# A change to a kernel

A Trainium2 kernel in raw Bass. Each change is traced through the code before it is run; then its result is given, and at the end why.

## The inputs

From the reference program:

~~~python
D_MODEL = 2048
BATCH = 1
SEQ = 256
DEPTH = 1
SSM_WIDTH = D_MODEL // 2
SSM_GROUP = 16
SSM_GROUPS = SSM_WIDTH // SSM_GROUP
SSM_STATE = 64
ATTN_WIDTH = D_MODEL - SSM_WIDTH
HEAD_DIM = 128
N_HEADS = ATTN_WIDTH // HEAD_DIM
DILATED_BRANCHES = ((128, 1), (512, 4), (2048, 16))
FFN_HIDDEN = ((8 * D_MODEL + 3 * 256 - 1) // (3 * 256)) * 256
IN_PROJ_WIDTH = SSM_WIDTH + 3 * ATTN_WIDTH
N_MOD = 6
DT_MIN = 1e-3
DT_MAX = 1e-1
NORM_EPS = 1e-6
MASK_VALUE = -1e30
DEPTH_2 = 2
GRID_W = 64
CTX_LEN = 256
ROPE_THETA = 10000.0
Q_BLOCK = 128
LN_EPS = 1e-6
RMS_EPS = 1e-6
A_HEADS = 8
A_Q_LORA = 768
A_KV_LORA = 512
A_NOPE = 128
A_ROPE = 64
A_V = 128
A_SCALE = (A_NOPE + A_ROPE) ** -0.5
B_HEADS = 8
B_KV_HEADS = 2
B_GROUP = B_HEADS // B_KV_HEADS
B_HEAD_DIM = 128
B_SCALE = B_HEAD_DIM ** -0.5
A_WIDTH = A_HEADS * A_V
B_WIDTH = B_HEADS * B_HEAD_DIM
ATTN_WIDTH_2 = A_WIDTH + B_WIDTH
C_EXPAND = 2
C_WIDTH = C_EXPAND * D_MODEL
C_GROUPS = 16
N_EVEN = (DEPTH_2 + 1) // 2
def setup_inputs(seed=0):
    out = dict(first_inputs(seed))
    for name, value in second_inputs(seed + 1).items():
        if name != "x":
            out[name + "_2"] = value
    return out
def setup_inputs(seed=0):
    import zlib
    import numpy as np
    out = dict(_drawn_inputs(seed))
    spreads = {}
    factors = {'norm1_w': 8.0,
     'ssm_a_re': 64.0,
     'ssm_a_im': 64.0,
     'ssm_log_dt': 64.0,
     'ssm_b_re': 64.0,
     'ssm_b_im': 64.0,
     'ssm_c_re': 64.0,
     'ssm_c_im': 64.0,
     'q_norm_w': 8.0,
     'k_norm_w': 8.0,
     'norm2_w': 8.0,
     'ctx_2': 8.0,
     'c_ctx_2': 5.682,
     'ada_b_2': 8.0,
     'ln_b_2': 4.135,
     'w_in_attn_2': 3.416,
     'wq_b_2': 8.0,
     'q_lora_norm_2': 8.0,
     'kv_lora_norm_2': 8.0,
     'wkv_b_2': 5.081,
     'q_norm_b_2': 24.734,
     'k_norm_b_2': 26.119,
     'w_out_attn_2': 3.517}
    for name, (base, spread) in spreads.items():
        noise = np.random.default_rng([zlib.crc32(name.encode()), seed]).standard_normal(out[name].shape)
        drawn = base * np.exp(spread * noise) if base else spread * noise
        out[name] = __import__('jax').numpy.asarray(drawn.astype(out[name].dtype))
    for name, factor in factors.items():
        out[name] = (out[name] * factor).astype(out[name].dtype)
    return out
~~~

## The kernel

This version passes the check below. Parts that the changes do not touch are left out, as marked.

~~~python
from contextlib import ExitStack
import numpy as np
import concourse.bass as bass
from concourse import mybir
P = 128
D = 2048
S = 256
TT = S // P
KT = D // P
CW = 512
F32 = mybir.dt.float32
F32R = mybir.dt.float32r
# ... lines 13 to 18 left out
HEADS, HD = 8, 128
# ... lines 20 to 29 left out
UPC = KT // 2
U_IN = 0
U_GLU = U_IN + 8 * UPC
U_OUT = U_GLU + 8
U_FFN = U_OUT + 4 * UPC
# ... lines 35 to 41 left out
for _n, _w in (("c", 16), ("c2", 16), ("cctx", 16), ("n1", 16), ("n2", 16), ("bada", 96), ("bada2", 96), ("qn", 1),
               ("kn", 1), ("ssmd", 8), ("ql", 6), ("kvl", 4), ("are", 32), ("aim", 32), ("ldt", 32), ("slope", 8)):
    COLS[_n] = slice(_o, _o + _w)
# ... lines 45 to 65 left out
def program(nc, dram, out):
# ... lines 67 to 87 left out
    hh = sb(ctx, "hh", [P, KT, S], F32R)
    hl = sb(ctx, "hl", [P, KT, S], F32R)
# ... lines 90 to 104 left out
    psum = ctx.enter_context(nc.psum_tensor("psum", [P, 8, CW], F32))
# ... lines 106 to 115 left out
    proj = sb(m, "proj", [P, TT, 4096])
# ... lines 117 to 120 left out
    row1 = proj[:, 1, 1024:3072]
# ... lines 122 to 129 left out
    def w_rows(w, kt, kn):
        return w.rearrange("(k p) n -> p k n", p=P)[:, kt:kt + kn]
    def load(sp, u, src, w=CW, per=0, i=None):
        kn = src.shape[1]
        if i is not None or u >= RING:
            sp.wait_ge(s_lo, at(u - RING + 1, per, i))
        sp.dma_start(raw[:, u % RING, 0:kn, 0:w], src).then_inc(s_raw[u % RING], 16)
    def high(act, u, w=CW, kn=2, per=0, i=None):
        act.wait_ge(s_raw[u % RING], 16 * (u // RING + 1) + (16 if u >= U_AIN + UPC else 0))
        if i is not None or u >= SPLITS:
            act.wait_ge(s_mm, at(u - SPLITS + 1, per, i))
        nc.scalar.copy(whi[:, u % SPLITS, 0:kn, 0:w], raw[:, u % RING, 0:kn, 0:w]).then_inc(s_hi, 1)
    def low(dve, u, w=CW, kn=2, per=0, i=None):
        dve.wait_ge(s_hi, at(u + 1, per, i))
        if i is not None or u >= SPLITS:
            dve.wait_ge(s_mm, at(u - SPLITS + 1, per, i))
        nc.vector.tensor_tensor(wlo[:, u % SPLITS, 0:kn, 0:w], raw[:, u % RING, 0:kn, 0:w],
                                whi[:, u % SPLITS, 0:kn, 0:w].bitcast(F32), ALU.subtract).then_inc(s_lo, 1)
    def multiply(pe, u, tiles, kt, last_kt, w=CW, kn=2, per=0, i=None, first_kt=0):
        pe.wait_ge(s_lo, at(u + 1, per, i))
        for k in range(kn):
            for ah, al, t, bank in tiles:
                o = psum[:, bank, 0:w]
                a = slice(t * P, t * P + P)
# ... lines 154 to 158 left out
    def multiply_turned(pe, u, kt, bank):
        pe.wait_ge(s_lo, u + 1)
        for k in range(2):
            for f in range(4):
                o = psum[:, bank + f // 2, f % 2 * S:(f % 2 + 1) * S]
                h, lw = (w[:, u % SPLITS, k, f * P:(f + 1) * P] for w in (whi, wlo))
                nc.tensor.matmul(o, h, hh[:, kt + k], start=(kt + k == 0 and f % 2 == 0), stop=False)
                nc.tensor.matmul(o, lw, hh[:, kt + k], start=False, stop=False)
                ins = nc.tensor.matmul(o, h, hl[:, kt + k], start=False, stop=(kt + k == KT - 1 and f % 2 == 1))
        ins.then_inc(s_mm, 1)
    def lat(b0):
        return [(hh, hl, t, b0 + t) for t in range(TT)]
# ... lines 171 to 186 left out
    def slots_sp(sp, m0, m1):
        for m in range(m0, m1):
            pair, kt = PE_PAIRS[m // 16], m % 16
            w, c = (dram["w_ada"][0], pair) if pair < 12 else (dram["ada_w_2"][0], pair - 12)
            t, landed, _, used = slot(m)
            if used:
                sp.wait_ge(s_aused, used)
            sp.dma_start(t, w[kt * P:(kt + 1) * P, c * 1024:(c + 1) * 1024]).then_inc(landed, 16)
    def rounds_pe(pe, r0, r1):
        for r in range(r0, r1):
# ... lines 197 to 210 left out
            for half in range(2):
                for e in range(2):
                    kt, g = (2 * r + e) % 16, 2 * half + e
                    ins = nc.tensor.matmul(psum[32 * g:32 * g + 32, SET_BANKS[st][0]],
                                           condz[:, vectors - 1, kt, 3 - pi:35 - pi],
                                           slot(2 * r + e)[0][:, half * CW:(half + 1) * CW], start=(pi == 0 and kt < 2),
# ... lines 217 to 225 left out
    def set_turn_pe(pe, st):
# ... lines 227 to 233 left out
        for half in range(2):
            for j in range(4):
                ins = nc.tensor.matmul(o[:, 4 * half + j], arow[:, j * P:(j + 1) * P], sel[:, half, 0:n],
# ... lines 237 to 248 left out
    def ada_src(q):
        if q < 24:
            w, c = dram["w_ada"][0], q
        elif q < 36:
            w, c = dram["ada_w_2"][0], q - 24
        else:
            w, c = dram["ada_w_2"][1], q - 36
# ... lines 256 to 302 left out
    def norm_rest_dve(dve, ch, k, src, xn, rms, beside=None):
# ... lines 304 to 318 left out
        for cs in (slice(0, CW), slice(CW, D)):
            for t in range(TT):
                if rms:
                    ins = nc.vector.tensor_scalar(xn[:, t, cs], src[:, t, cs], rstd[:, t], None, ALU.mult)
                else:
                    ins = nc.vector.tensor_scalar(xn[:, t, cs], src[:, t, cs], mv[:, t, 0:1], rstd[:, t],
                                                  ALU.subtract, ALU.mult)
# ... lines 326 to 357 left out
    def turn_pool(pool, k, h32, oh, ol):
        for r in range(8):
            pool.wait_ge(s_hh, 8 * k + r + 1)
            nc.gpsimd.tensor_tensor(ol[:, 2 * r:2 * r + 2], h32[:, r % 2], oh[:, 2 * r:2 * r + 2].bitcast(F32),
                                    ALU.subtract).then_inc(s_hl, 1)
# ... lines 363 to 373 left out
    def gate_pe(pe, k, diag, bank=6, r0=0, r1=4):
# ... lines 375 to 380 left out
    def gate_act(act, k, row, bank=6, r0=0, r1=4):
# ... lines 382 to 402 left out
    yT = bt_x[:].rearrange("p g n -> p (g n)").rearrange("p (f s) -> p f s", f=8)
# ... lines 404 to 410 left out
    junk = xf[:, 1024:2048]
# ... lines 412 to 419 left out
    s_y, s_yd, s_yv, s_yg, s_yh, s_yl = (sem(n) for n in ("y_summed", "y_skip", "y_skipped", "y_gelu", "y_high", "y_low"))
    s_stg, s_qkt, s_qkT, s_sc, s_mx, s_ex, s_pr, s_pt, s_pT, s_pv, s_ya = (sem("a1_" + n) for n in (
# ... lines 422 to 424 left out
    s_sg, s_gt, s_gy, s_gh, s_gl = (sem("glu_" + n) for n in ("sigmoid", "turned", "y", "high", "low"))
# ... lines 426 to 434 left out
    def ssm_params_dve(dve, ch):
# ... lines 436 to 446 left out
        ch(V.tensor_scalar(kk, kk, MAGIC, None, ALU.subtract))
# ... lines 448 to 460 left out
        ch(V.tensor_scalar(nr, ar, 1.0, None, ALU.subtract))
# ... lines 462 to 471 left out
        tt(zi, t0, t1, ALU.subtract)
# ... lines 473 to 478 left out
        tt(bbar[:, 0], bbar[:, 0], btmp, ALU.subtract)
# ... lines 480 to 482 left out
        def double(pw, n):
# ... lines 484 to 489 left out
            tt(pw[:, 0, :, n:2 * n], ta, tb, ALU.subtract)
# ... lines 491 to 504 left out
    def windows_dve(dve, ch):
        V = nc.vector
        for h in range(2):
            gs = slice(16 * h, 16 * h + 16)
            br, bi = W[:, 0, gs, 3], W[:, 1, gs, 3]
            for i in range(3):
                ar, ai = (apow[:, q, gs, 2 - i:3 - i].broadcast_to([P, 16, 2 * GCH]) for q in range(2))
                for q, (u, v, op) in enumerate(((br, bi, ALU.subtract), (bi, br, ALU.add))):
# ... lines 513 to 518 left out
    def reads_dve(dve, ch):
# ... lines 520 to 522 left out
        for b in range(2):
            g = slice(16 * b, 16 * b + 16)
# ... lines 525 to 534 left out
            V.tensor_tensor(ct[b][:, 1], ct[b][:, 1], ctmp, ALU.subtract).then_inc(s_ct, 1)
# ... lines 536 to 544 left out
    def bt4(pair, ri):
        n = 2 * (pair % 16) + ri
        if pair < 16:
            return proj[:, n // 16, 1024 + P * (n % 16):1024 + P * (n % 16) + P]
        if n < 16:
            return proj[:, n // 8, 3072 + P * (n % 8):3072 + P * (n % 8) + P]
        return bt_x[:, n - 16]
    def bt4_group(g):
        n = 4 * (g % 8)
        if g < 8:
            return proj[:, n // 16, 1024 + P * (n % 16):1024 + P * (n % 16) + CW]
        if n < 16:
            return proj[:, n // 8, 3072 + P * (n % 8):3072 + P * (n % 8) + CW]
# ... lines 558 to 594 left out
    def u4(b):
        return proj[:, :, CW * b:CW * b + CW].rearrange("p t (g m) -> p t g m", m=64)
    def u_turn_pe(pe, b):
# ... lines 598 to 602 left out
        for f in range(4):
            for t in range(TT):
                ft = 4 * b + f
                ins = nc.tensor.transpose(psum[:, 4 + f // 2, (f % 2) * S + t * P:(f % 2) * S + t * P + P],
                                          proj[:, t, ft * P:(ft + 1) * P], ident[:])
# ... lines 608 to 635 left out
    def scan(pool, ch, b):
        h = hs[:, b]
        hv = h.rearrange("p r g (c j) -> p r g c j", j=8)
        g = slice(16 * b, 16 * b + 16)
# ... lines 640 to 663 left out
        for ro, pi, ei, op in ((0, 0, 0, ALU.add), (0, 1, 1, ALU.subtract), (1, 0, 1, ALU.add), (1, 1, 0, ALU.add)):
# ... lines 665 to 672 left out
    def y_pe(pe, b):
# ... lines 674 to 684 left out
        ins.then_inc(s_y, 1)
    def y_dve(dve, b):
        dve.wait_ge(s_y, b + 1)
# ... lines 688 to 692 left out
        nc.vector.tensor_tensor(v, v, psum[:, 4:6].rearrange("p t (g m) -> p t g m", m=64), ALU.add).then_inc(s_yv, 1)
    def y_act(act, b, j0):
        act.wait_ge(s_yv, b + 1)
        for j in (j0, j0 + 1):
            for pp in range(4):
                o = yT[32 * pp:32 * pp + 32, 4 * b:4 * b + 4].rearrange("p (t f) (m j) -> p t f m j", t=2, j=4)[:, :, :, :, j]
                ins = nc.scalar.activation(o, u4(b)[32 * j:32 * j + 32, :, pp::4], ACT.Gelu_apprx_tanh)
        ins.then_inc(s_yg, 1)
    def y_high(act, q):
        if q == 0:
            act.wait_ge(s_mm, U_GLU)
        act.wait_ge(s_yg, 2 * (q // 2) + 2)
        nc.scalar.copy(hh[:, 2 * q:2 * q + 2], yT[:, 2 * q:2 * q + 2]).then_inc(s_yh, 1)
    def y_low(dve, q):
        dve.wait_ge(s_yh, q + 1)
        nc.vector.tensor_tensor(hl[:, 2 * q:2 * q + 2], yT[:, 2 * q:2 * q + 2], hh[:, 2 * q:2 * q + 2].bitcast(F32),
                                ALU.subtract).then_inc(s_yl, 1)
    def a1_square_act(act, qq, half):
        act.wait_ge(s_inev, 3 * half + qq + 3)
        if qq + 2 * half:
            act.wait_ge(s_sqr, qq + 2 * half)
# ... lines 714 to 720 stand in the diff
        dve.wait_ge(s_sqr, 2 * half + 2)
        v = msq[:].rearrange("p t (q h) -> p t q h", q=2)[:, :, :, 4 * half:4 * half + 4]
        nc.vector.tensor_scalar(v, v, 1.0 / HD, RMS_EPS, ALU.mult, ALU.add).then_inc(s_ms, 1)
    def a1_norms_pool(pool, half):
        pool.wait_ge(s_ms, half + 1)
        e = mhalf[:].rearrange("p (t q h) -> p t q h", t=TT, q=2)[:, :, :, 0:4]
        v, r = (a[:].rearrange("p t (q h) -> p t q h", q=2)[:, :, :, 4 * half:4 * half + 4] for a in (msq, rqk))
        nc.gpsimd.tensor_tensor(r, v, e, ALU.pow).then_inc(s_rq, 1)
    qk = proj[:, :, 1024:3072].rearrange("p t (q n) -> p t q n", q=2)
    def a1_stage_act(act, h):
        act.wait_ge(s_rq, h // 4 + 1)
        if h == 0:
            act.wait_ge(s_y, 1)
        else:
            act.wait_ge(s_qkt, h)
        for t in range(TT):
            for qq in range(2):
                ins = nc.scalar.activation(staged[:, t, qq], qk[:, t, qq, h * HD:(h + 1) * HD], ACT.Copy,
                                           scale=rqk[:, t, 8 * qq + h:8 * qq + h + 1])
        ins.then_inc(s_stg, 1)
    def a1_turn_pe(pe, h, i=None):
        pe.wait_ge(s_stg, at(h + 1, 1, i))
        if h == 0:
            pe.wait_ge(s_inev, 4)
        if i is not None or h >= 1:
            pe.wait_ge(s_qkT, at(h, 1, i))
        for qq in range(2):
            for t in range(TT):
                ins = nc.tensor.transpose(psum[:, 2, qq * S + t * P:qq * S + t * P + P], staged[:, t, qq], ident[:])
        ins.then_inc(s_qkt, 1)
    def a1_qkT_act(act, h, i=None):
        act.wait_ge(s_qc, 1)
        act.wait_ge(s_qkt, at(h + 1, 1, i))
        if i is not None or h >= 1:
            act.wait_ge(s_sc, at(h, 1, i))
        nc.scalar.activation(qkT[:, 0], psum[:, 2, 0:S], ACT.Copy, scale=qcol[:, 0:1])
        nc.scalar.activation(qkT[:, 1], psum[:, 2, S:2 * S], ACT.Copy, scale=cols[:, COLS["kn"]]).then_inc(s_qkT, 1)
# ... lines 758 to 776 left out
    def a1_exp_act(act, h, i=None):
        act.wait_ge(s_mx, at(h + 1, 1, i))
        for t in range(TT):
            ins = nc.scalar.activation(prob[:, t], prob[:, t], ACT.Exp, bias=neg[:, t:t + 1])
        ins.then_inc(s_ex, 1)
# ... lines 782 to 788 left out
    def a1_pturn_pe(pe, h, i=None):
        pe.wait_ge(s_pr, at(h + 1, 1, i))
        if h == 0:
            pe.wait_ge(s_inev, 5)
        if i is not None or h >= 1:
            pe.wait_ge(s_pT, at(h, 1, i))
        for kt in range(2):
            for t in range(TT):
                ins = nc.tensor.transpose(psum[:, 0, kt * S + t * P:kt * S + t * P + P],
                                          prob[:, t, kt * P:(kt + 1) * P], ident[:])
        ins.then_inc(s_pt, 1)
# ... lines 800 to 804 left out
    def a1_pv_pe(pe, h, i=None):
        pe.wait_ge(s_pT, at(h + 1, 1, i))
        if i is not None or h >= 1:
            pe.wait_ge(s_ya, at(h, 1, i))
        for t in range(TT):
            for kt in range(t + 1):
                ins = nc.tensor.matmul(psum[:, 1, t * P:(t + 1) * P], probT[:, kt, t * P:(t + 1) * P],
                                       proj[:, kt, bass.ds(at(3072 + h * HD, HD, i), HD)], start=(kt == 0), stop=(kt == t))
        ins.then_inc(s_pv, 1)
    def a1_y_dve(dve, h, i=None):
        dve.wait_ge(s_pv, at(h + 1, 1, i))
        dve.wait_ge(s_pr, h + 1)
        for t in range(TT):
            ins = nc.vector.tensor_scalar(proj[:, t, bass.ds(at(1024 + h * HD, HD, i), HD)], psum[:, 1, t * P:(t + 1) * P],
                                          rden[:, h % 2, t:t + 1], None, ALU.mult)
        ins.then_inc(s_ya, 1)
    def a1_out_pe(pe, r0, r1):
        if r0 == 0:
            pe.wait_ge(s_ya, 8)
        for r in range(r0, r1):
            if r >= 2:
                pe.wait_ge(s_al, r - 1)
            for j in range(2):
                for t in range(TT):
                    ft = 2 * r + j
                    ins = nc.tensor.transpose(psum[:, 2 + r % 2, j * S + t * P:j * S + t * P + P],
                                              proj[:, t, 1024 + ft * P:1024 + (ft + 1) * P], ident[:])
            ins.then_inc(s_at, 1)
    def a1_out_act(act, r0, r1):
        for r in range(r0, r1):
            act.wait_ge(s_at, r + 1)
            nc.scalar.copy(hh[:, 8 + 2 * r:10 + 2 * r], psum[:, 2 + r % 2].rearrange("p (a b) -> p a b", a=2)
                           ).then_inc(s_ah, 1)
    def a1_out_dve(dve, r0, r1):
        for r in range(r0, r1):
            dve.wait_ge(s_ah, r + 1)
            nc.vector.tensor_tensor(hl[:, 8 + 2 * r:10 + 2 * r], psum[:, 2 + r % 2].rearrange("p (a b) -> p a b", a=2),
                                    hh[:, 8 + 2 * r:10 + 2 * r].bitcast(F32), ALU.subtract).then_inc(s_al, 1)
    sg = xaf[:, 2048:4096].rearrange("p (c a n) -> p c a n", c=2, a=2)
    def glu_mult_pe(pe, n):
        if n == 0:
            pe.wait_ge(s_yl, 4)
        if n == 4:
            pe.wait_ge(s_sg, 1)
        multiply(pe, U_GLU + n, lat(4), 2 * (n % 4), 7)
    def glu_sigmoid_act(act, c):
        act.wait_ge(s_mm, U_GLU + 4 * c + 4)
        nc.scalar.activation(sg[:, c], psum[:, 4:6], ACT.Sigmoid).then_inc(s_sg, 1)
    def glu_turn_pe(pe, c):
        pe.wait_ge(s_sg, 2)
        for r in range(2):
            n = 2 * c + r
            if n >= 2:
                pe.wait_ge(s_gy, n - 1)
            for j in range(2):
                for t in range(TT):
                    f = 2 * r + j
                    ins = nc.tensor.transpose(psum[:, 4 + n % 2, j * S + t * P:j * S + t * P + P],
                                              sg[:, c, t, f * P:(f + 1) * P], ident[:])
            ins.then_inc(s_gt, 1)
    def glu_act(act):
# ... lines 866 to 882 stand in the diff
            for j in range(2 * UPC):
                load(sp, u0 + j, w_rows(w, 2 * order[j % UPC], 2)[:, :, bass.ds(at(c0 + (j // UPC) * CW, 2 * CW, i), CW)],
                     per=2 * UPC, i=i)
        if peel:
            step(None)
        for i in range(int(peel), steps):
            step(i)
    def pairs_act(act, u0, steps, evac, beside=None):
        def step(i, first=False, beside=None):
            for j in range(2 * UPC):
                if evac and j % UPC == 3 and not (first and j == 3):
                    evac(act, j // UPC - 1, 2, i)
                high(act, u0 + j, per=2 * UPC, i=i)
                if beside:
                    beside(act, j)
        step(None, True)
        if beside:
            step(1)
            step(2, beside=beside)
        for i in range(3 if beside else 1, steps):
            step(i)
        if evac:
            evac(act, 2 * steps - 1, 0, None)
    def pairs_dve(dve, u0, steps, evac=None, ch=None, ch_per=0, before_last=None):
        def step(i, first=False):
            for j in range(2 * UPC):
                if evac and j % UPC == 3 and not (first and j == 3):
                    evac(dve, j // UPC - 1, 2, i)
                if first and u0 == U_OUT and j < 7:
                    continue
                g = 7 if u0 == U_OUT else 6
                if i is None and j in (g, g + 1):
                    gate_dve(dve, 0 if u0 == U_OUT else 2, 32 if u0 == U_OUT else 128, diag, j - g + 2, j - g + 3)
# ... lines 916 to 940 left out
    def in_evac(act, o):
        c = IN_ORDER[o]
        act.wait_ge(s_mm, U_IN + UPC * (o + 1))
        if o in (2, 4):
            act.wait_ge(s_L, o // 2)
        nc.scalar.copy(proj[:, :, c * CW:(c + 1) * CW], psum[:, IN_BANK[o]:IN_BANK[o] + 2]).then_inc(s_inev, 1)
    def in_load(sp, n):
        c = IN_ORDER[n // UPC]
        load(sp, U_IN + n, w_rows(dram["w_in"][0], 2 * (n % UPC), 2)[:, :, c * CW:(c + 1) * CW])
    def in_mult(pe, n):
        o, j = n // UPC, n % UPC
        if j == 0 and o >= 2:
            pe.wait_ge(s_inev, o - 1)
            if o == 6:
                pe.wait_ge(s_yv, 1)
        multiply(pe, U_IN + n, lat(IN_BANK[o]), 2 * j, KT - 1)
    def glu_load(sp, n):
        c, j = n // 4, n % 4
        load(sp, U_GLU + n, w_rows(dram["ssm_w_glu"][0], 2 * j, 2)[:, :, c * CW:(c + 1) * CW])
    def in_sp(sp):
        for n in range(8 * UPC):
            if n in (0, 4):
                sp.wait_ge(s_ktp, 1 + n // 4)
                sp.wait_ge(s_wt, 8 + 2 * n)
            in_load(sp, n)
            if n == 48:
                sp.wait_ge(s_y, 1)
                sp.dma_start(dist, dram["dist"].rearrange("(t p) s -> p t s", p=P)).then_inc(s_dist, 16)
                sp.dma_start(count, dram["count"].rearrange("(t p) s -> p t s", p=P)).then_inc(s_dist, 16)
        for n in range(3):
            glu_load(sp, n)
        sp.wait_ge(s_y, 2)
# ... lines 973 to 979 stand in the diff
            if n < 8:
                pe.wait_ge(s_hl, n + 1)
            in_mult(pe, n)
            if n < 6:
                turn_pe(pe, 0, xn, 0, n + 2, n + 3)
            for b in range(2):
                if n == 12 + 8 * b:
                    u_turn_pe(pe, b)
                if n == 16 + 8 * b:
                    ends_pe(pe, b)
            if n == 38:
                y_pe(pe, 0)
            if n == 40:
                a1_turn_pe(pe, 0)
# ... lines 994 to 1004 stand in the diff
                y_pe(pe, 1)
            in_mult(pe, u + 4)
            in_mult(pe, u + 5)
            a1_pv_pe(pe, h)
        a1_turn_pe(pe, 4)
        in_mult(pe, 61)
        a1_pturn_pe(pe, 3)
        in_mult(pe, 62)
# ... lines 1013 to 1020 stand in the diff
        rounds_pe(pe, 36, 38)
        a1_pv_pe(pe, 4)
        a1_turn_pe(pe, 6)
        glu_mult_pe(pe, 0)
        glu_mult_pe(pe, 1)
        a1_pturn_pe(pe, 5)
        rounds_pe(pe, 38, 40)
        glu_mult_pe(pe, 2)
        a1_scores_pe(pe, 6)
        glu_mult_pe(pe, 3)
        rounds_pe(pe, 40, 41)
        a1_pv_pe(pe, 5)
        a1_turn_pe(pe, 7)
        rounds_pe(pe, 41, 44)
        a1_pturn_pe(pe, 6)
        glu_mult_pe(pe, 4)
        glu_mult_pe(pe, 5)
        a1_scores_pe(pe, 7)
        rounds_pe(pe, 44, 47)
        a1_pv_pe(pe, 6)
        glu_mult_pe(pe, 6)
        glu_mult_pe(pe, 7)
        a1_pturn_pe(pe, 7)
        rounds_pe(pe, 47, 48)
        glu_turn_pe(pe, 0)
        rounds_pe(pe, 48, 52)
        a1_pv_pe(pe, 7)
        set_turn_pe(pe, 1)
        glu_turn_pe(pe, 1)
    def in_act(act):
        for n in range(2):
            high(act, U_IN + n)
        act.wait_ge(s_ct, 2)
        act.wait_ge(s_ktp, 2)
        for n in range(2):
            turn_act(act, 0, h32, hh, n, n + 1)
        for n in range(2, 8):
            high(act, U_IN + n)
            turn_act(act, 0, h32, hh, n, n + 1)
        for n in range(8, 42):
            if n >= UPC and n % UPC == 3:
                in_evac(act, n // UPC - 1)
            for b in range(2):
                if n == 16 + 8 * b:
                    u4_act(act, b)
# ... lines 1066 to 1088 stand in the diff
                in_evac(act, 5)
            a1_pT_act(act, h)
# ... lines 1091 to 1096 stand in the diff
            a1_exp_act(act, h + 1)
            high(act, U_IN + u + 7)
        high(act, U_IN + 57)
        a1_qkT_act(act, 3)
        high(act, U_IN + 58)
        in_evac(act, 6)
        a1_pT_act(act, 2)
        a1_square_act(act, 1, 1)
        high(act, U_IN + 59)
        high(act, U_IN + 60)
        a1_exp_act(act, 3)
# ... lines 1108 to 1124 stand in the diff
        a1_stage_act(act, 6)
        a1_exp_act(act, 5)
        high(act, U_GLU + 2)
        high(act, U_GLU + 3)
        a1_qkT_act(act, 6)
        a1_pT_act(act, 5)
        a1_stage_act(act, 7)
        a1_exp_act(act, 6)
        high(act, U_GLU + 4)
        high(act, U_GLU + 5)
        a1_qkT_act(act, 7)
        glu_sigmoid_act(act, 0)
        a1_pT_act(act, 6)
# ... lines 1138 to 1148 stand in the diff
        for r in range(4):
            a1_out_act(act, r, r + 1)
            if r < 3:
                high(act, U_OUT + 4 + r)
    def in_dve(dve, ch):
        for n in range(44):
            if n < 8:
                turn_dve(dve, 0, h32, mscale, modc[:, 0:16], n, n + 1)
# ... lines 1157 to 1174 stand in the diff
            a1_prob_dve(dve, ch, h + 1)
            a1_y_dve(dve, h)
            low(dve, U_IN + u + 7)
        low(dve, U_IN + 57)
        low(dve, U_IN + 58)
        a1_mean_dve(dve, 1)
        a1_max_dve(dve, ch, 3)
        low(dve, U_IN + 59)
        a1_prob_dve(dve, ch, 3)
        low(dve, U_IN + 60)
        low(dve, U_IN + 61)
        y_dve(dve, 1)
        a1_y_dve(dve, 2)
        low(dve, U_IN + 62)
        a1_max_dve(dve, ch, 4)
        low(dve, U_IN + 63)
        a1_prob_dve(dve, ch, 4)
        a1_y_dve(dve, 3)
        for q in range(4):
            y_low(dve, q)
        a1_max_dve(dve, ch, 5)
        low(dve, U_GLU)
        low(dve, U_GLU + 1)
        a1_y_dve(dve, 4)
        a1_prob_dve(dve, ch, 5)
        low(dve, U_GLU + 2)
        low(dve, U_GLU + 3)
        a1_max_dve(dve, ch, 6)
        a1_y_dve(dve, 5)
        a1_prob_dve(dve, ch, 6)
        low(dve, U_GLU + 4)
        low(dve, U_GLU + 5)
        a1_max_dve(dve, ch, 7)
        low(dve, U_GLU + 6)
# ... lines 1209 to 1219 stand in the diff
        low(dve, U_OUT + 4)
        a1_out_dve(dve, 1, 2)
        dve.wait_ge(s_mcol, 2)
        gate_dve(dve, 0, 32, diag, 0, 2)
        low(dve, U_OUT + 5)
# ... lines 1225 to 1242 stand in the diff
                    pe.wait_ge(s_al, j - 3)
            if j == 0 and c >= 2:
                pe.wait_ge(s_oev, c - 1)
            if n in (4, 5, 7, 8):
                r = (4, 5, 7, 8).index(n)
                gate_pe(pe, 0, diag, 7, r, r + 1)
            if n == 30:
                set_turn_pe(pe, 2)
            multiply(pe, U_OUT + n, lat(2 * (c % 2)), 2 * j, KT - 1)
            if n < 4:
                a1_out_pe(pe, n, n + 1)
            if n < 28:
                rounds_pe(pe, 52 + n, 53 + n)
    def out_act(act):
        for n in range(7, 4 * UPC):
            if n in (7, 8, 10, 11):
                r = (7, 8, 10, 11).index(n)
                gate_act(act, 0, row1, 7, r, r + 1)
            high(act, U_OUT + n)
        set_row_act(act, 2)
    s_oev = sem("mixed_added")
    mixed_tmp = xaf[:, 0:2 * CW].rearrange("p (t n) -> p t n", t=TT)
    def gated(dve, ch, c, per, i, u0, dst, src, scale, s_ev, row, mixed_tmp, b0=0):
        dve.wait_ge(s_growc, 4 if u0 == U_OUT else 12)
        if u0 == U_OUT and c == 0:
# ... lines 1268 to 1310 left out
    def hidden_sp(sp, H, c, q=None, perq=0, lo=0):
        n = 24 if not isinstance(c, int) or c > 0 else 16
        before = (c - 1) * CW if isinstance(c, int) else sp.snap((c - 1) * CW)
        for j in range(n):
            if j < 16:
                w, col = ((H.wg, H.gcol), (H.wu, H.ucol))[j // 8]
                src = w_rows(w, 2 * (j % 8), 2)[:, :, bass.ds(before + (CW + col), CW)]
# ... lines 1318 to 1321 left out
            load(sp, src=src, **H.unit(c, j))
# ... lines 1323 to 1326 left out
            if not H.fourier and c == 9 and j == 0:
                sp.wait_ge(s_acc, 16 * 16)
                sp.dma_start(actx, dram["ctx_2"][0].rearrange("(t p) n -> p t n", p=P)).then_inc(s_ctx, 16)
# ... lines 1330 to 1333 left out
            if not H.fourier and 1 <= c <= 8 and j % 3 == 2:
                slots_sp(sp, 160 + 8 * (c - 1) + j // 3, 160 + 8 * (c - 1) + j // 3 + 1)
    def tables_sp(sp):
        sp.wait_ge(s_post, 2)
        table = dram["dft"].rearrange("(t p) n -> p t n", p=P)
        sp.dma_start(dft[:, :, 0:129], table[:, :, 0:129]).then_inc(s_dft, 16)
        sp.dma_start(dft[:, :, 129:256], table[:, :, 257:384]).then_inc(s_dft, 16)
        sp.dma_start(dft2[:], dram["dft2"].rearrange("(t p) n -> p t n", p=P)).then_inc(s_dft, 16)
        sp.dma_start(lng[:], dram["ln_g_2"][1].partition_broadcast(P)).then_inc(s_rows, 16)
        sp.dma_start(lnb[:], dram["ln_b_2"][1].partition_broadcast(P)).then_inc(s_rows, 16)
    def hidden_end_sp(sp, H):
        c = H.steps
        for jj in range(8):
            src = w_rows(H.wd, 4 * (c - 1) + 2 * (jj % 2), 2)[:, :, (jj // 2) * CW:(jj // 2 + 1) * CW]
            load(sp, H.u0 + 24 * c - 8 + jj, src)
# ... lines 1349 to 1353 left out
    def hidden_low_dve(dve, H, c, r):
# ... lines 1355 to 1357 left out
        nc.vector.tensor_tensor(hidl[:, 2 * r:2 * r + 2], hid4[:, 2 * r:2 * r + 2],
                                hidh[:, 2 * r:2 * r + 2].bitcast(F32), ALU.subtract).then_inc(H.l, 1)
# ... lines 1360 to 1376 left out
    def hidden_act(act, H, c):
        first = isinstance(c, int) and c == 0
        if first:
            turn_act(act, 4 if H.fourier else 1, h32, hh, 0, 4)
            high(act, **H.unit(c, 4))
        for j in range(4 if first else 0, 16 if first else 24):
# ... lines 1383 to 1403 left out
            if first and 5 <= j < 9:
                turn_act(act, 4 if H.fourier else 1, h32, hh, j - 1, j)
# ... lines 1406 to 1427 left out
    def hidden_product_dve(dve, H, c):
# ... lines 1429 to 1440 left out
        ch(nc.vector.tensor_tensor(o[:, :, :, 255:128:-1], even, odd, ALU.subtract))
# ... lines 1442 to 1520 left out
    def hidden_tail_dve(dve, ch, H, n):
        cs = slice(n * CW, (n + 1) * CW)
# ... lines 1523 to 1535 left out
    def last_norm_dve(dve, ch):
# ... lines 1537 to 1541 left out
        for t in range(TT):
            ch(nc.vector.scalar_tensor_tensor(out=x[:, t], in0=x[:, t], scalar=mv[:, t, 0:1], in1=lng[:],
                                              op0=ALU.subtract, op1=ALU.mult))
        ch.wait()
        dve.wait_ge(s_rs, 7)
        for t in range(TT):
            for b in range(2):
                cs = slice(1024 * b, 1024 * b + 1024)
                nc.vector.scalar_tensor_tensor(out=x[:, t, cs], in0=x[:, t, cs], scalar=rstd[:, t], in1=lnb[:, cs],
                                               op0=ALU.mult, op1=ALU.add).then_inc(s_post, 1)
    def hidden_dft1_pe(pe, H, c):
# ... lines 1553 to 1555 left out
        for t in range(TT):
            for g in range(2):
                for half in range(2):
                    ins = nc.tensor.matmul(psum[:, 2 + t, g * S:(g + 1) * S],
                                           ub[:, g, half * S + t * P:half * S + t * P + P], dft[:, half],
                                           start=(half == 0), stop=(half == 1))
        ins.then_inc(H.f1, 1)
    def hidden_dft2_pe(pe, H, c):
# ... lines 1564 to 1566 left out
        for g in range(2):
            for half in range(2):
                o = psum[:, 2 + g, half * S:(half + 1) * S]
                for t in range(TT):
                    nc.tensor.matmul(o[:, 0:129], dfts[:, 2 * g + t, half * P:half * P + P], dft[:, t, 0:129],
                                     start=(t == 0), stop=(t == TT - 1))
                for t in range(TT):
                    ins = nc.tensor.matmul(o[:, 129:256], dfts[:, 2 * g + t, S + half * P:S + half * P + P], dft2[:, t, 1:128],
# ... lines 1575 to 1640 left out
    ffn = Hidden("ffn", U_FFN, dram["w_ffn_gate"][0], dram["w_ffn_up"][0], dram["w_ffn_down"][0], 0, 0, FFN_CH, False)
    fou = Hidden("fourier", U_FOU, dram["w_in_fourier_2"][0], dram["w_in_fourier_2"][0], dram["w_out_fourier_2"][0],
# ... lines 1643 to 1670 left out
    wqk = sb(g2, "wqk", [P, 2, HD])
# ... lines 1672 to 1717 left out
    def ctx_load(sp, k):
        c, w = CTX[k // UPC]
        load(sp, U_CTX + k, w_rows(dram["w_in_attn_2"][0], 2 * (k % UPC), 2)[:, :, c:c + w], w)
# ... lines 1721 to 1754 left out
    def ctx_act(act):
        for k in range(3 * UPC):
            if k in (11, 19):
                ctx_evac(act, k // UPC - 1)
            if 12 <= k < 20:
                turn_act(act, 3, h32, hh, k - 12, k - 11)
            high(act, U_CTX + k, CTX[k // UPC][1])
    def tail_dve(dve, ch, n):
        cs = slice(n * CW, (n + 1) * CW)
# ... lines 1764 to 1791 left out
    def ain_sp(sp):
        w = dram["w_in_attn_2"][0]
        for a in range(6 * UPC):
            c, wd, b = AIN[a // UPC]
            u, rows = U_AIN + a, w_rows(w, 2 * (a % UPC), 2)
            if a // UPC == 1:
                load(sp, u, rows[:, :, c:c + S], S)
                sp.dma_start(raw[:, u % RING, :, S:S + ROPE], rows[:, :, 1280:1344]).then_inc(s_raw[u % RING], 16)
            else:
                load(sp, u, rows[:, :, c:c + wd], wd)
# ... lines 1802 to 1811 left out
    def squares_act(act, g):
# ... lines 1813 to 1815 left out
        for k in range(8):
            v = kvb[:, k // 2, k % 2 * HD:(k % 2 + 1) * HD] if g == 0 else qb[:, k // 4, (4 * g - 4 + k % 4) * HD:(4 * g - 3 + k % 4) * HD]
            m = 22 + k if g == 0 else 6 + 8 * (k // 4) + 4 * g - 4 + k % 4
            ins = nc.scalar.activation(junk2[:, P * k:P * k + P], v, ACT.Square, accum_out=ms6[:, m:m + 1])
# ... lines 1820 to 1831 left out
    def z_stats_dve(dve, ch, g):
# ... lines 1833 to 1847 left out
        k = slice(0, 2) if g == 0 else slice(2, 6)
# ... lines 1849 to 1855 left out
    def z_mean_dve(dve, g):
        dve.wait_ge(s_sq, (1, 3)[g])
        k = slice(22, 30) if g == 0 else slice(6, 22)
        nc.vector.tensor_scalar(ms6[:, k], ms6[:, k], 1.0 / HD, RMS_EPS, ALU.mult, ALU.add).then_inc(s_m2, 1)
# ... lines 1860 to 1868 left out
    def kvb_scale_dve(dve, ch):
# ... lines 1870 to 1872 left out
        for t in range(4):
            v = kvb[:, t, 0:256].rearrange("p (h e) -> p h e", h=2)
            ch(V.tensor_tensor(v, v, r6[:, 22 + 2 * t:24 + 2 * t].unsqueeze(2).broadcast_to([P, 2, HD]), ALU.mult))
        ch.wait()
        for t in range(4):
            v = kvb[:, t, 0:256].rearrange("p (h e) -> p h e", h=2)
            ch(V.tensor_tensor(v, v, wqk[:, 1:2].broadcast_to([P, 2, HD]), ALU.mult))
# ... lines 1880 to 1883 left out
    def qb_scale_dve(dve, ch, t):
# ... lines 1885 to 1888 left out
        ch(V.tensor_tensor(v, v, r6[:, 6 + 8 * t:14 + 8 * t].unsqueeze(2).broadcast_to([P, 8, HD]), ALU.mult))
        ch.wait()
        ch(V.tensor_tensor(v, v, wqk[:, 0:1].broadcast_to([P, 8, HD]), ALU.mult))
# ... lines 1892 to 1905 left out
        ins = V.tensor_tensor(v, v, t, ALU.add)
# ... lines 1907 to 1935 left out
    def z_pool(pool, g):
        k = (slice(0, 2), slice(2, 6), slice(22, 30), slice(6, 22))[g]
# ... lines 1938 to 1965 left out
    def z_turn_dve(dve, r):
        dve.wait_ge(s_zh, r + 1)
        for j in range(2 if r < 3 else 1):
# ... lines 1969 to 1973 left out
            ins = nc.vector.scalar_tensor_tensor(out=o, in0=i0, scalar=cols[:, c:c + 1], in1=h.bitcast(F32),
                                                 op0=ALU.mult, op1=ALU.subtract)
        ins.then_inc(s_zl, 1)
    def k_turn_pe(pe, r):
# ... lines 1978 to 1982 left out
        for j in range(2 if r == 0 else 4):
            if r == 0:
                ins = nc.tensor.transpose(psum[0:64, 6, j * P:(j + 1) * P], kpe[:, j], ident[:])
            else:
                ins = nc.tensor.transpose(psum[:, 8 - r, j * P:(j + 1) * P], kvb[:, j, (r - 1) * HD:r * HD], ident[:])
# ... lines 1988 to 2000 left out
    def pair_load(sp, i, s):
        kn, w = pair_unit(s)
        if s < 6:
            src = w_rows(dram["wq_b_2"][0], s, 1)[:, :, 384 * i:384 * i + 384]
        elif s in (8, 9):
            src = w_rows(dram["wkv_b_2"][0], 2 * (s - 8), 2)[:, :, 512 * i:512 * i + 512]
        else:
            c = 2880 + CW * GATE_COLS[i]
            src = w_rows(dram["w_in_attn_2"][0], 2 * gate_unit(s), 2)[:, :, c:c + CW]
        load(sp, U_PAIR + 16 * i + s, src, w)
# ... lines 2011 to 2048 left out
    def head_turn_pe(pe, i, k):
# ... lines 2050 to 2057 left out
        for t in range(TT):
# ... lines 2059 to 2062 left out
            else:
                h = head(i, k)
                ins = nc.tensor.transpose(psum[:, 0, t * P:(t + 1) * P], qb[:, t, h * HD:(h + 1) * HD], ident[:])
# ... lines 2066 to 2069 left out
    def head_scores_pe(pe, i, k):
# ... lines 2071 to 2074 left out
        for t in range(TT):
            a = slice(t * P, t * P + P)
# ... lines 2077 to 2093 left out
    def head_pv_pe(pe, i, k):
# ... lines 2095 to 2097 left out
        for kt in range(4):
            g = 256 + (head(i, k) // 4) * HD
            v = kvp[:, kt, 256 * k + 128:256 * k + 256] if k < 2 else kvb[:, kt, g:g + HD]
# ... lines 2101 to 2143 left out
        ins = nc.scalar.copy(qT2[:, 0], psum[:, 0, 0:S])
# ... lines 2145 to 2226 left out
    def head_y_dve(dve, i, k):
# ... lines 2228 to 2230 left out
        o = (yA if k < 2 else qb)[:, :, h * HD:(h + 1) * HD]
        nc.vector.tensor_copy(o, psum[:, 4, 0:S].rearrange("p (t n) -> p t n", t=TT)).then_inc(s_y2, 1)
    def gate_mult_dve(dve, half):
        dve.wait_ge(s_ge, 2 * half + 2)
        dve.wait_ge(s_y2, 8 * half + 8)
        for b, y in enumerate((yA, qb)):
            v = y[:, :, CW * half:CW * half + CW]
# ... lines 2238 to 2283 left out
    def y2_high_act(act, j):
# ... lines 2285 to 2287 left out
        nc.scalar.copy(y2_part(hh, p), y2_pair(p)).then_inc(s_yh2, 1)
    def y2_low_dve(dve, j):
        p = KORD[j]
        dve.wait_ge(s_yh2, j + 1)
        nc.vector.tensor_tensor(y2_part(hl, p), y2_pair(p), y2_part(hh, p).bitcast(F32), ALU.subtract).then_inc(s_yl2, 1)
# ... lines 2293 to 2329 left out
    def mid_norm_dve(dve, ch):
# ... lines 2331 to 2335 left out
        for t in range(TT):
            ch(nc.vector.scalar_tensor_tensor(out=x[:, t], in0=x[:, t], scalar=mv[:, t, 0:1], in1=gain3,
                                              op0=ALU.subtract, op1=ALU.mult))
# ... lines 2339 to 2359 left out
    def rest_sp(sp):
        ctx_sp(sp)
        sp.wait_ge(s_tp, 24)
        sp.dma_start(rope_a[:], dram["rope_a"].rearrange("(t p) n -> p t n", p=P)).then_inc(s_ropes, 16)
        sp.dma_start(rope_b[:], dram["rope_b"].rearrange("(t p) n -> p t n", p=P)).then_inc(s_ropes, 16)
        sp.dma_start(wqk[:, 0], dram["q_norm_b_2"][0].partition_broadcast(P)).then_inc(s_ropes, 16)
        sp.dma_start(wqk[:, 1], dram["k_norm_b_2"][0].partition_broadcast(P)).then_inc(s_ropes, 16)
# ... lines 2367 to 2370 left out
        pairs_sp(sp, U_AOUT, dram["w_out_attn_2"][0], 1, order=KORD)
        sp.wait_ge(s_pv2, 16)
        sp.dma_start(gain3, dram["ln_g_2"][0].partition_broadcast(P)).then_inc(s_rows, 16)
        sp.dma_start(bias3[:], dram["ln_b_2"][0].partition_broadcast(P)).then_inc(s_rows, 16)
        pairs_sp(sp, U_AOUT + 2 * UPC, dram["w_out_attn_2"][0], 1, c0=2 * CW, order=KORD)
        fourier_steps(sp, lambda c, q, per, lo: hidden_sp(sp, fou, c, q, per, lo))
        hidden_end_sp(sp, fou)
        for t in range(TT):
            for b in range(2):
                sp.wait_ge(s_post, 3 + 2 * t + b)
                cs = slice(1024 * b, 1024 * b + 1024)
                sp.dma_start(out[0, t * P:(t + 1) * P, cs], x[:, t, cs]).then_inc(s_out, 16)
        sp.wait_ge(s_out, 64)
    def rest_pool(pool):
# ... lines 2385 to 2387 left out
        turn_pool(pool, 3, h32, hh, hl)
# ... lines 2389 to 2392 left out
        turn_pool(pool, 4, h32, hh, hl)
# ... lines 2394 to 2430 left out
    def _(sp):
        sp.dma_start(cols[:], dram["cols"]).then_inc(s_const, 16)
        sp.dma_start(ident[:], dram["ident"]).then_inc(s_one, 16)
        sp.dma_start(pre[:, 1024:3072].rearrange("p (r n) -> p r n", r=2), dram["b_pad"].rearrange("r p n -> p r n")).then_inc(s_b, 16)
        slots_sp(sp, 0, 4)
        sp.dma_start(x[:], dram["x"][0].rearrange("(t p) n -> p t n", p=P)).then_inc(s_x, 16)
        sp.dma_start(pre[:, 4096:6144].rearrange("p (r n) -> p r n", r=2), dram["c_pad"].rearrange("r p n -> p r n")).then_inc(s_cpad, 16)
        slots_sp(sp, 4, 64)
# ... lines 2439 to 2444 left out
    def _(pool):
# ... lines 2446 to 2453 left out
        turn_pool(pool, 0, h32, hh, hl)
# ... lines 2455 to 2459 left out
        turn_pool(pool, 1, h32, hh, hl)
# ... lines 2461 to 2488 left out
    def _(dve):
# ... lines 2490 to 2494 left out
        for half in range(2):
            rows = slice(64 * half, 64 * half + 64)
            ins = nc.vector.tensor_tensor(sel[rows, half], ident[rows, 64 * half:64 * half + 8],
                                          ident[rows, 64 * half + 32:64 * half + 40], ALU.add)
# ... lines 2499 to 2501 left out
        nc.vector.tensor_scalar(qcol[:], cols[:, COLS["qn"]], HD ** -0.5, None, ALU.mult).then_inc(s_qc, 1)
# ... lines 2503 to 2518 left out
        pairs_dve(dve, U_OUT, 2, ch=ch, ch_per=2, before_last=before_ffn,
                  evac=lambda e, c, per, i: gated(e, ch, c, per, i, U_OUT, x, x, 1.0, s_oev, row1, mixed_tmp))
# ... lines 2521 to 2573 left out
def kernel(**inputs):
# ... lines 2575 to 2600 left out
    for k in ("x", "ctx_2", "w_ada", "ada_w_2", "w_in", "ssm_w_glu", "w_out", "w_ffn_gate", "w_ffn_up", "w_ffn_down",
# ... lines 2602 to 2606 left out
    dram = {k: nc.dram_tensor("in_" + k, v.shape, F32, kind="ExternalInput").ap() for k, v in arrays.items()}
    out = nc.dram_tensor("out", (1, S, D), F32, kind="ExternalOutput").ap()
    program(nc, dram, out)
    r = run_bass_kernel_spmd(nc, [{"in_" + k: v for k, v in arrays.items()}], core_ids=[0])
    return r.results[0]["out"]
~~~

## The check

Each version is built for the chip and then run in the instruction-level simulator with its race detector on. The run must end, and the outputs must be finite and agree with the reference within bounds. A version can fail by a data race, a semaphore race, a deadlock, NaN or inf, wrong values, a read of memory that it has not written, or a refusal by the build. The simulator fills memory that was never written with NaN and refuses most reads of bytes that still belong to an earlier tile. The race detector takes semaphore waits and drains, with what follows from them, as order. Queue order serves between TensorE's matmuls and transposes, except in the row-tile case below; on another engine it does not order a compute instruction's write after an earlier compute instruction's read, whatever the distance. It also counts as data races, when nothing orders them, two engines on one PSUM bank and 32-partition quadrant, reads included; two matmuls from different row tiles of one tiling mode into one bank and quadrant; and two Pool instructions in which different Q7 cores both read or both write the same 16 partitions, the cores being counted from each operand's start partition. A wait on an engine's compute instruction covers its earlier compute instructions. Most reads of SBUF or PSUM bytes last written under another tensor's name are refused, padding included.

## Change 1, to the kernel above

~~~diff
--- before.py
+++ after.py
@@ -714,7 +714,8 @@
         for t in range(TT):
             for h in range(4 * half, 4 * half + 4):
                 k = P * (4 * t + h % 4)
-                ins = nc.scalar.activation(junk[:, k:k + P], qk[:, t, qq, h * HD:(h + 1) * HD], ACT.Square,
+                dump = junk[:, k:k + P] if half else proj[:, t, 1536 + P * h:1536 + P * h + P]
+                ins = nc.scalar.activation(dump, qk[:, t, qq, h * HD:(h + 1) * HD], ACT.Square,
                                            accum_out=msq[:, t, 8 * qq + h:8 * qq + h + 1])
         ins.then_inc(s_sqr, 1)
     def a1_mean_dve(dve, half):
@@ -866,17 +867,14 @@
         for n in range(4):
             act.wait_ge(s_gy, n + 1)
             nc.scalar.copy(hh[:, 2 * n:2 * n + 2], yT[:, 2 * n:2 * n + 2]).then_inc(s_gh, 1)
-    def glu_dve(dve):
-        for n in range(5):
-            if n < 4:
-                dve.wait_ge(s_gt, n + 1)
-                v = yT[:, 2 * n:2 * n + 2]
-                nc.vector.tensor_tensor(v, v, psum[:, 4 + n % 2].rearrange("p (a b) -> p a b", a=2),
-                                        ALU.mult).then_inc(s_gy, 1)
-            if n >= 1:
-                k = slice(2 * n - 2, 2 * n)
-                dve.wait_ge(s_gh, n)
-                nc.vector.tensor_tensor(hl[:, k], yT[:, 2 * n - 2:2 * n], hh[:, k].bitcast(F32), ALU.subtract).then_inc(s_gl, 1)
+    def glu_product_dve(dve, n):
+        dve.wait_ge(s_gt, n + 1)
+        v = yT[:, 2 * n:2 * n + 2]
+        nc.vector.tensor_tensor(v, v, psum[:, 4 + n % 2].rearrange("p (a b) -> p a b", a=2), ALU.mult).then_inc(s_gy, 1)
+    def glu_low_dve(dve, n):
+        k = slice(2 * n, 2 * n + 2)
+        dve.wait_ge(s_gh, n + 1)
+        nc.vector.tensor_tensor(hl[:, k], yT[:, k], hh[:, k].bitcast(F32), ALU.subtract).then_inc(s_gl, 1)
     ADA_AFTER = (0, 2, 3, 5, 6, 8, 9, 11)
     def pairs_sp(sp, u0, w, steps, i0=0, c0=0, peel=False, order=tuple(range(8))):
         def step(i):
@@ -973,7 +971,13 @@
         slots_sp(sp, 64, 72)
         for n in range(3, 8):
             glu_load(sp, n)
-        slots_sp(sp, 72, 104)
+        slots_sp(sp, 72, 84)
+        for n in range(4):
+            out_load(sp, n)
+        slots_sp(sp, 84, 96)
+        for n in range(4, 6):
+            out_load(sp, n)
+        slots_sp(sp, 96, 104)
     def in_pe(pe):
         turn_pe(pe, 0, xn, 0, 0, 2)
         for n in range(43):
@@ -994,11 +998,17 @@
         a1_scores_pe(pe, 0)
         for h in range(3):
             u = 43 + 6 * h
-            a1_turn_pe(pe, h + 1)
+            if h:
+                a1_turn_pe(pe, h + 1)
             in_mult(pe, u)
+            if h == 0:
+                a1_turn_pe(pe, h + 1)
             in_mult(pe, u + 1)
-            a1_pturn_pe(pe, h)
+            if h:
+                a1_pturn_pe(pe, h)
             in_mult(pe, u + 2)
+            if h == 0:
+                a1_pturn_pe(pe, h)
             in_mult(pe, u + 3)
             a1_scores_pe(pe, h + 1)
             if h == 2:
@@ -1013,8 +1023,8 @@
         a1_scores_pe(pe, 4)
         in_mult(pe, 63)
         a1_pv_pe(pe, 3)
+        a1_turn_pe(pe, 5)
         pe.wait_ge(s_inev, 8)
-        a1_turn_pe(pe, 5)
         rounds_pe(pe, 32, 36)
         a1_pturn_pe(pe, 4)
         a1_scores_pe(pe, 5)
@@ -1066,23 +1076,23 @@
                 if n == 20 + 8 * b:
                     ends_act(act, b)
             high(act, U_IN + n)
-            if n == 39:
-                act.wait_ge(s_y, 1)
+            if n == 36:
                 a1_square_act(act, 0, 0)
                 a1_square_act(act, 1, 0)
+        high(act, U_IN + 42)
         a1_stage_act(act, 0)
+        high(act, U_IN + 43)
         y_act(act, 0, 0)
-        high(act, U_IN + 42)
         a1_qkT_act(act, 0)
-        y_act(act, 0, 2)
+        high(act, U_IN + 44)
+        a1_stage_act(act, 1)
+        high(act, U_IN + 45)
         in_evac(act, 4)
-        high(act, U_IN + 43)
-        a1_stage_act(act, 1)
         a1_exp_act(act, 0)
-        high(act, U_IN + 44)
         for h in range(2):
             u = 43 + 6 * h
-            high(act, U_IN + u + 2)
+            if h:
+                high(act, U_IN + u + 2)
             a1_qkT_act(act, h + 1)
             high(act, U_IN + u + 3)
             if h == 1:
@@ -1091,6 +1101,8 @@
             high(act, U_IN + u + 4)
             a1_stage_act(act, h + 2)
             high(act, U_IN + u + 5)
+            if h == 0:
+                y_act(act, 0, 2)
             if h:
                 a1_square_act(act, 0, 1)
             high(act, U_IN + u + 6)
@@ -1108,17 +1120,19 @@
         high(act, U_IN + 61)
         high(act, U_IN + 62)
         a1_stage_act(act, 4)
+        high(act, U_IN + 63)
         y_act(act, 1, 0)
         a1_qkT_act(act, 4)
         a1_pT_act(act, 3)
-        high(act, U_IN + 63)
         a1_stage_act(act, 5)
+        a1_exp_act(act, 4)
+        in_evac(act, 7)
+        a1_qkT_act(act, 5)
+        y_high(act, 0)
+        y_high(act, 1)
         y_act(act, 1, 2)
-        in_evac(act, 7)
-        a1_exp_act(act, 4)
-        a1_qkT_act(act, 5)
-        for q in range(4):
-            y_high(act, q)
+        y_high(act, 2)
+        y_high(act, 3)
         for n in range(2):
             high(act, U_GLU + n)
         a1_pT_act(act, 4)
@@ -1138,11 +1152,11 @@
         high(act, U_GLU + 6)
         high(act, U_GLU + 7)
         a1_exp_act(act, 7)
+        high(act, U_OUT)
+        high(act, U_OUT + 1)
         glu_sigmoid_act(act, 1)
         a1_pT_act(act, 7)
         set_row_act(act, 1)
-        high(act, U_OUT)
-        high(act, U_OUT + 1)
         glu_act(act)
         high(act, U_OUT + 2)
         high(act, U_OUT + 3)
@@ -1157,18 +1171,19 @@
             for b in range(2):
                 if n == 15 + 8 * b:
                     u4_dve(dve, b)
-            if n == 41:
+            if n == 43:
                 y_dve(dve, 0)
-            if n == 42:
+            if n == 38:
                 a1_mean_dve(dve, 0)
             low(dve, U_IN + n)
         dve.wait_ge(s_dist, 32)
         a1_max_dve(dve, ch, 0)
         low(dve, U_IN + 44)
+        low(dve, U_IN + 45)
         a1_prob_dve(dve, ch, 0)
         for h in range(2):
             u = 43 + 6 * h
-            for k in range(2, 6):
+            for k in range(2 + (h == 0), 6):
                 low(dve, U_IN + u + k)
             a1_max_dve(dve, ch, h + 1)
             low(dve, U_IN + u + 6)
@@ -1209,11 +1224,18 @@
         low(dve, U_GLU + 7)
         a1_y_dve(dve, 6)
         a1_prob_dve(dve, ch, 7)
+        low(dve, U_OUT)
+        low(dve, U_OUT + 1)
+        glu_product_dve(dve, 0)
+        glu_product_dve(dve, 1)
+        glu_low_dve(dve, 0)
         a1_y_dve(dve, 7)
         set_store_dve(dve, 1)
-        low(dve, U_OUT)
-        low(dve, U_OUT + 1)
-        glu_dve(dve)
+        glu_low_dve(dve, 1)
+        glu_product_dve(dve, 2)
+        glu_product_dve(dve, 3)
+        glu_low_dve(dve, 2)
+        glu_low_dve(dve, 3)
         low(dve, U_OUT + 2)
         low(dve, U_OUT + 3)
         a1_out_dve(dve, 0, 1)
@@ -1225,18 +1247,23 @@
         a1_out_dve(dve, 2, 3)
         low(dve, U_OUT + 6)
         a1_out_dve(dve, 3, 4)
+    def out_load(sp, n):
+        load(sp, U_OUT + n, w_rows(dram["w_out"][0], 2 * (n % UPC), 2)[:, :, (n // UPC) * CW:(n // UPC + 1) * CW])
     def out_sp(sp):
-        for n in range(4 * UPC):
-            load(sp, U_OUT + n, w_rows(dram["w_out"][0], 2 * (n % UPC), 2)[:, :, (n // UPC) * CW:(n // UPC + 1) * CW])
-            if n == 3:
+        slots_sp(sp, 104, 106)
+        for n in range(6, 4 * UPC):
+            out_load(sp, n)
+            if n == 6:
                 sp.wait_ge(s_pr, 8)
                 sp.dma_start(x[:], dram["x"][0].rearrange("(t p) n -> p t n", p=P)).then_inc(s_x, 16)
-            if n < 28:
-                slots_sp(sp, 104 + 2 * n, 106 + 2 * n)
+            slots_sp(sp, 94 + 2 * n, 96 + 2 * n)
+        slots_sp(sp, 158, 160)
     def out_pe(pe):
         for n in range(4 * UPC):
             c, j = n // UPC, n % UPC
             if c == 0:
+                if j == 0:
+                    pe.wait_ge(s_ya, 8)
                 if j < 4:
                     pe.wait_ge(s_gl, j + 1)
                 else:
~~~

### Trace

1. The hunks in order.
 - Squares: half 0 dumps into proj columns 1536+128h, h 0..3, instead of `junk`.
 - `glu_dve` is split into `glu_product_dve` and `glu_low_dve` (s_gt, s_gy, s_gh, s_gl, banks 4/5).
 - `in_sp`: out units 0..5 are loaded between slots 72..104.
 - `in_pe`: turn(1) and pturn(0) move later; turn(5) moves before the s_inev 8 wait.
 - `in_act`: squares go to n==36 without the s_y wait; highs 42..45, evac 4, y_act, evac 7, y_high and highs OUT 0/1 move.
 - `in_dve`: mean to n==38, y_dve(0) to n==43, low 45 earlier; the GLU pieces interleave with y(7) and set_store(1).
 - `out_sp`: starts at unit 6, slot index 94+2n. `out_pe`: new wait s_ya 8.

2. Dump bytes. q heads 4..7 are proj 1536..2047, column block 3. The square waits `3 * half + qq + 3` give s_inev 3 and 4 for half 0, and 6 and 7 for half 1. So block 3 arrives at evac 5, and V's first half at evac 4 (pturn waits s_inev 5). Evac 5 rewrites every dumped byte before the half 1 squares read q heads 4..7.

3. Are older readers of those bytes finished? `bt4` puts pairs 0..15 in proj 1024..3071. Evac 2 waits s_L 1 and evac 3 writes further columns there with no new wait. The squares follow evac 3 (n==35) and wait s_inev 4. The increments of s_L are left out, but evac 3 already rests on the same condition for its part of the region.

4. Write after write on ScalarE. The qq=1 squares reuse the qq=0 bytes behind `act.wait_ge(s_sqr, qq + 2 * half)`. Evac 5 comes after stage(0), which waits s_rq 1, from s_ms 1, from s_sqr 2. `junk` is now first used at half 1, after stage(0)'s `act.wait_ge(s_y, 1)`. `msq` is written before s_y now; its allocation is left out, though it is addressed as a tensor of its own (`msq[:]`), unlike the view `junk`.

5. Start of the attention, for a cycle. PE does 40, turn(0), 41, 42, scores(0). turn(0) needs stage(0), behind high 42, which needs s_mm 43-SPLITS while PE has given 41. That takes SPLITS of 2. The passing code needs 2 as well: turn(4) needs stage(4), behind high 62 (s_mm 63-SPLITS), with 61 given. stage(0) needs mean(0) at n==38; low 37 needs high 37, after the squares. Closed.

6. scores(0) needs qkT(0), behind high 43 and y_act(0,0), which needs s_yv 1. y_dve(0) stands before low 43 and needs y_pe(0), after unit 38. Then 43, turn(1) (stage(1), behind high 44, s_mm 45-SPLITS with 44 given), 44, 45, pturn(0). prob(0) needs exp(0), behind high 45 and evac 4; all are reachable. Unit 48 needs s_inev 5 and s_yv 1, both given. Highs run 42,43,44,45,46..50 and lows 44,45,46,47,48,49,50: none missing or doubled.

7. Around unit 63. PE: 62, scores(4), 63, pv(3), turn(5), s_inev 8. qkT(4) is behind high 63 (s_mm 64-SPLITS, 63 given) and y_act(1,0), fed by y_dve(1) after low 61. exp(4) needs max(4), after scores(4). evac 7 needs unit 63, whose low follows max(4). turn(5) needs stage(5), before exp(4). pv(4), the first reader of V's second half, still follows the s_inev 8 wait. y_high(0), y_high(1) need s_yg 2 and s_mm 64; y_high(2), y_high(3) need s_yg 4, after y_act(1,2). Closed.

8. SP: can the out loads starve rounds? First bound RING from the passing code: glu_load(7) waits s_lo 72-RING before slots 72, while rounds 36 needs slot 72 and low 66 stands behind y(4), after rounds 38. So 72-RING is at most 66 and RING at least 6. In the new order PE stops before round 42 (slot 84) until out_load(3), which needs s_lo 76-RING, at most 70. Lows 68 and 69 precede max(7), and high 69 needs s_mm 70-SPLITS with 68 given. s_lo reaches 70: just enough.

9. Then PE can reach round 47 (slots 94, 95) and stops before 48. out_load(5) needs s_lo 78-RING, at most 72; low GLU+7 gives 72. In `out_sp`, slots 104..106, then n=6 gives 106..108, n=31 gives 156..158, and the last call 158..160: contiguous. Round 52+n (n at least 1) follows out_load(n+5), needing s_lo at most 72+n, while PE has multiplied unit 72+n. Holds for n=1, 15 and 26; round 79 adds only the last slot call. The x load waits s_pr 8, met earlier.

10. GLU tail. PE's glu_turn(0) needs s_sg 2, behind highs 72, 73 (s_mm 74-SPLITS with 72 given). The products 0 and 1 need only s_gt. glu_low(0) needs s_gh 1, behind pT(7) and set_row(1) on ScalarE. pT(7) needs prob(7), which precedes the lows of 72; set_row(1)'s waits are left out, and the rounds before set_turn(1) do not need later VectorE work. glu_turn(1) waits s_gy 1, 2. product 2 follows y(7) and set_store(1), whose producers pv(7) and set_turn(1) precede glu_turn(1). No cycle shows.

11. GLU memory. product 0 overwrites yT: y_low's reads are covered by s_yl 4, units 64..71, sigmoid, s_sg and s_gt. glu_act's hh write and glu_low's hl write stand behind the same chain through s_mm 72. Banks 4/5 are reused behind s_gy.

12. Lost order: s_gl 1 used to imply y(7) and set_store(1). Unit 72 writes banks 0/1 while y(7) reads bank 1; the new `pe.wait_ge(s_ya, 8)` closes that. For set_store(1), its bank is unseen. It cannot be 4/5, since glu_turn(0)'s data waits there in the passing code while set_turn(1) writes. Set 2's turn runs in the output projection, whose units take banks 0/1 and 2/3 in turn, which points to 6 or 7. Bank 7's gate at n==4 waits s_al 1, after set_store(1). If the turn used a bank of unit 72, a1_out(0) or round 52, a race would remain; the printed lines do not show it.

13. Weighing: no printed line gives a fault. The riskiest new access is unit 72's write to bank 1, closed by the s_ya 8 wait; the residue is set_store(1)'s bank. The tightest wait, out_load(3), is met even if RING is only 6, and then exactly. The forecast is a pass, with a race as the remaining risk.

Verdict before the run: it passes the check (chance of passing: 77 in 100).

### Result

The version passed the check. It also gave the right result on a Trainium2 chip.

## Why change 1 passed

A near version failed with a data race:

~~~text
PsumBankConflict: PSUM bank conflict (core 0): PE WRITE(psum) and the earlier DVE READ(psum) both use PSUM bank 1, partitions 0-31, and nothing orders them: the earlier instruction is DVE instruction #322 and engine PE is only synchronized with DVE instructions through #320.
Prior Instruction I-6492 : DVE TensorScalarPtr out=[dt.float32@proj_set+6016:[[8192, 128], [1, 128]]] in=[dt.float32@psum_set+640:[[4096, 128], [1, 128]], dt.float32@rden_set+3:[[4, 128], [1, 1]]] op0=AluOpType.mult reverse0=False op1=AluOpType.bypass reverse1=False apply_transpose=False is_tensor_scalar_addr=False is_scalar_tensor_tensor=False is_tensor_tensor_scan=False negate_second_output=False  update:S[a1_y]++1
[cut]
~~~

From that version to this one:

~~~diff
--- before.py
+++ after.py
@@ -1263,4 +1263,6 @@
             c, j = n // UPC, n % UPC
             if c == 0:
+                if j == 0:
+                    pe.wait_ge(s_ya, 8)
                 if j < 4:
                     pe.wait_ge(s_gl, j + 1)
~~~

The place most easily broken is PSUM bank 1 at the start of the output projection. `a1_y_dve` for head 7 reads it. The first trip of `out_pe` calls `multiply` with `lat(2 * (c % 2))`, which for c=0 gives banks 0 and 1.

In the earlier kernel the whole of `glu_dve` stood after `a1_y_dve(dve, 7)`, so `pe.wait_ge(s_gl, j + 1)` at j=0 also covered that read. This change puts `glu_low_dve(dve, 0)` before `a1_y_dve(dve, 7)`, so s_gl 1 no longer covers it. The existing `pe.wait_ge(s_ya, 8)` in `a1_out_pe` comes only after the first multiply.

The near version lacks only the two lines that add `pe.wait_ge(s_ya, 8)` at j=0. Its message names DVE #322. The operands decode to head 7, t=1: psum 640 is 512+128, proj 6016 is 4096+1024+896, and rden 3 is 2·1+1. PE was ordered only through #320, likely `glu_low_dve(dve, 0)`. The PE write is likely the multiply of unit 72.

The deciding rule comes from the check and the message, and the Trainium skill's PSUM page agrees: two engines on one bank and quadrant need an order. The added wait gives it. The chip run of this version was right; the near version on a chip is not run.

The trace in hindsight. The forecast was right. Step 12 decided it: it found that s_gl 1 had lost its cover of y(7) and named the new s_ya 8 wait, which is exactly what the near version's message confirms.

Step 8 is false in "after rounds 38": `a1_pv_pe(pe, 4)` follows `rounds_pe(pe, 36, 38)`, so y(4) comes after rounds 36 and 37 and before round 38. The bound of 66 lows, and so RING at least 6, stands.

Steps 3, 10 and 12 rested on left-out lines: the s_L increments, the waits of `set_row_act`, and the bank read by `set_store_dve`. The pass settles that these leave no race or deadlock in the simulator. It does not reveal the bank, so "6 or 7" remains a guess.

To carry over. When one step of a VectorE sequence is hoisted above a PSUM read, check every TensorE wait on that step's semaphore: it may have covered the read by position alone, and the next write to that bank then needs another wait that covers the read, such as one on the read's own semaphore.
